# A change to a kernel

A Trainium2 kernel in raw Bass. Each change is traced through the code before it is run; then its result is given, and at the end why.

## The inputs

From the reference program:

~~~python
D_MODEL = 1024
BATCH = 1
SEQ = 1024
DEPTH = 1
CHUNK = 64
Q_BLOCK = 128
PLE_DIM = 256
D_FF = 4 * D_MODEL
EPS = 1e-6
GLA_HEADS = 4
GLA_DK = D_MODEL // 16
GLA_DV = D_MODEL // 8
GLA_GATE_RANK = 16
GLA_TAU = 16.0
GLA_WIDTH = GLA_HEADS * GLA_DV
MLA_HEADS = 8
MLA_NOPE = 64
MLA_ROPE = 32
MLA_V = 64
MLA_QK = MLA_NOPE + MLA_ROPE
MLA_Q_RANK = 256
MLA_KV_RANK = 128
MLA_WIDTH = MLA_HEADS * MLA_V
ROPE_THETA = 10000.0
D_MIX = GLA_WIDTH + MLA_WIDTH
IN_SPLITS = (GLA_HEADS * GLA_DK, GLA_HEADS * GLA_DK, GLA_WIDTH, GLA_GATE_RANK,
             GLA_WIDTH, MLA_Q_RANK, MLA_KV_RANK, MLA_ROPE)
D_IN = (GLA_HEADS * GLA_DK * 2 + GLA_WIDTH * 2 + GLA_GATE_RANK
        + MLA_Q_RANK + MLA_KV_RANK + MLA_ROPE)
POOL_WINDOWS = (2, 4, 8, 16)
N_POOL_GROUPS = len(POOL_WINDOWS)
POOL_WIDTH = D_MODEL // 2
POOL_GC = POOL_WIDTH // N_POOL_GROUPS
HEAD_DIM = 64
N_Q_HEADS = (D_MODEL // 2) // HEAD_DIM
N_KV_HEADS = 2
GROUP = N_Q_HEADS // N_KV_HEADS
WINDOW = 128
BLOCK = 128
def setup_inputs(seed=0):
    out = dict(first_inputs(seed))
    for name, value in second_inputs(seed + 1).items():
        if name != "x":
            out[name + "_2"] = value
    return out
def setup_inputs(seed=0):
    import zlib
    import numpy as np
    out = dict(_drawn_inputs(seed))
    spreads = {}
    factors = {'gla_gate_b': 2.89,
     'mla_q_norm': 6.879,
     'mla_kv_norm': 3.632,
     'qk_norm_q': 6.492,
     'qk_norm_k': 6.408,
     'ple_norm': 14.731,
     'b_ple_gate': 14.937,
     'b_in_2': 4.556,
     'attn_sinks_2': 8.0,
     'gla_gate_w2': 3.274,
     'gla_out_norm': 3.25}
    for name, (base, spread) in spreads.items():
        noise = np.random.default_rng([zlib.crc32(name.encode()), seed]).standard_normal(out[name].shape)
        drawn = base * np.exp(spread * noise) if base else spread * noise
        out[name] = __import__('jax').numpy.asarray(drawn.astype(out[name].dtype))
    for name, factor in factors.items():
        out[name] = (out[name] * factor).astype(out[name].dtype)
    return out
~~~

## The kernel

This version passes the check below. Parts that the changes do not touch are left out, as marked.

~~~python
import math
from contextlib import ExitStack
import concourse.bass as bass
import numpy as np
from concourse import mybir
F32 = mybir.dt.float32
F32R = mybir.dt.float32r
I32 = mybir.dt.int32
ACT = mybir.ActivationFunctionType
ALU = mybir.AluOpType
AX_X = mybir.AxisListType.X
P = 128
S = 1024
D = 1024
DT = D // P
HALF = 512
WIN = S // P
EPS = 1e-6
CHUNK = 64
GH, GDK, GDV, GRANK = 4, 64, 128, 16
NCH = S // CHUNK
MH, NOPE, ROPE, QKD = 8, 64, 32, 96
LEVELS = [32, 16, 8, 4, 2, 1]
PIECES = [(qt, c0, min((qt + 1) * P - c0, HALF)) for qt in range(WIN) for c0 in range(0, (qt + 1) * P, HALF)]
PIECES_T = [(half, kt, max(half * HALF, kt * P), (half + 1) * HALF - max(half * HALF, kt * P))
            for half in range(2) for kt in range(4 * half + 4)]
HD, NQ, NKV = 64, 8, 2
POOL_W = (2, 4, 8, 16)
NEG = -1e30
B_PP, B_WIN, B_WOUT, B_MLP1 = 0, 2, 18, 26
# ... lines 31 to 36 left out
def build(nc, t):
    ctx = ExitStack()
    with ctx:
        base = (nc.sbuf_base + 31) // 32 * 32
        nc.bump_sbuf(int(207.75 * 1024) + base - nc.sbuf_base)
        def at(name, shape, kb, dt=F32):
            return nc.alloc_sbuf_tensor_at(name, shape, dt, offset=base + int(kb * 1024))
        def sem(name):
            return ctx.enter_context(nc.semaphore(name))
        XB, PB, QB_, WB, TB, RB, CB = 0, 32, 96, 160, 184, 192, 204
        X = at("X", [P, DT, S], XB)
        opP_hi, opP_lo = at("opP_hi", [P, DT, S], PB, F32R), at("opP_lo", [P, DT, S], PB + 32, F32R)
        opQ_hi, opQ_lo = at("opQ_hi", [P, DT, S], QB_, F32R), at("opQ_lo", [P, DT, S], QB_ + 32, F32R)
        w_stage = at("w_stage", [P, 2, 1024], WB)
        w_hi, w_lo = at("w_hi", [P, 2, 1024], WB + 8, F32R), at("w_lo", [P, 2, 1024], WB + 16, F32R)
        T = at("T", [P, 2, S], TB)
# ... lines 53 to 56 left out
        ident = at("ident", [P, P], CB + 0.5)
        col = at("col", [P, NCOL], CB + 1)
        small = at("small", [P, 64], CB + 1.5)
        eps_c, one_c, halfpi_c = small[:, 0:1], small[:, 1:2], small[:, 2:3]
        p_hi, p_lo = at("p_hi", [P, 2, S], QB_, F32R), at("p_lo", [P, 2, S], QB_ + 8, F32R)
        p_f = at("p_f", [P, 2, S], QB_ + 16)
        ppout = at("ppout", [P, DT, S], QB_ + 32)
        Z = at("Z", [P, 16, S], QB_)
# ... lines 65 to 71 stand in the diff
        lmask = at("lmask", [P, len(LEVELS), CHUNK], RB + 9.5, I32)
        SC = at("SC", [P, 2, 2, WIN, P], PB)
        ST8 = at("ST8", [P, 2, NCH, P], PB + 16)
        KDT = at("KDT", [P, WIN, 256], PB + 32)
        QX = at("QX", [P, 2, S], PB + 40)
        SQG = at("SQG", [P, 2, S], PB + 48)
        decay = small[:, 8:40]
        head_root = [KE[h // 2][:, h % 2, :] for h in range(GH)]
        head_gate = [E[:, 0, :], E[:, 1, :], Bc[:, 0, :], Bc[:, 1, :]]
        LSQ = at("LSQ", [P, 3, S], XB)
        LRT = at("LRT", [P, 2, S], XB + 16)
        QK = at("QK", [P, 2, 2, S], XB)
        SQ = at("SQ", [P, 2, S], XB + 16)
        SW = at("SW", [P, 2, S], XB + 24)
        RR = at("RR", [P, 2, S], PB)
        CT, SN = at("CT", [P, S], PB + 8), at("SN", [P, S], PB + 12)
        PT = at("PT", [P, 4, HALF], PB + 32)
        VA = at("VA", [P, 2, WIN, P], PB + 40)
# ... lines 90 to 93 left out
        mrow = at("mrow", [P, P], QB_ + 20.5)
        pos_i = at("pos_i", [P, S], XB + 28, I32)
        ang, kf, ki = at("ang", [P, S], PB + 56), at("kf", [P, S], PB + 60), at("ki", [P, S], XB + 24, I32)
        mx8 = small[:, 40:48]
        mxb = small[:, 48:52]
        Z2 = at("Z2", [P, 10, S], QB_)
        tabC, tabS = at("tabC", [P, S], QB_ + 40), at("tabS", [P, S], QB_ + 44)
        swq = at("swq", [P, 4, S], XB + 16)
# ... lines 102 to 112 stand in the diff
        icnt = at("icnt", [P, 4, 16], CB + 1.75)
        m8, e8, d8, r8 = (small[:, 48 + 0:56], small[:, 56:64], small[:, 8:16], small[:, 16:24])
        nm8 = small[:, 24:32]
        Xre = at("Xre", [P, DT, S], PB + 32)
        ps = ctx.enter_context(nc.psum_tensor("ps", [P, 8, HALF], F32))
        def banks(a, n):
            return ps[:, a:a + n, :].rearrange("p a b -> p (a b)")
        w_landed = [sem("w_landed0"), sem("w_landed1")]
        w_hi_done, w_lo_done = sem("w_hi_done"), sem("w_lo_done")
        mm_done, evac_done = sem("mm_done"), sem("evac_done")
        operand_hi, operand_ready = sem("operand_hi"), sem("operand_ready")
        sq_done, ssq_done, stat_done, r_done = sem("sq_done"), sem("ssq_done"), sem("stat_done"), sem("r_done")
        x_landed = [sem(f"x_landed{k}") for k in range(DT)]
        x_back = [sem("x_back0"), sem("x_back1")]
        p_landed, cst_landed, ones_set = sem("p_landed"), sem("cst_landed"), sem("ones_set")
        pp_mm, pp_evac, pp_spilled = sem("pp_mm"), sem("pp_evac"), sem("pp_spilled")
        act_step, dve_step, pool_step = sem("act_step"), sem("dve_step"), sem("pool_step")
        relu_sq = sem("relu_sq")
# ... lines 131 to 143 stand in the diff
            return ap.to_broadcast(shape)
        class Link:
            def __init__(self, eng, steps):
                self.eng, self.steps, self.n = eng, steps, 0
            def __call__(self, ins):
                ins.then_inc(self.steps, 1)
                self.n += 1
                self.eng.wait_ge(self.steps, self.n)
        def tile(ap, n):
            return ap[:, n, :] if isinstance(n, int) else ap[:, bass.ds(n, 1), :].rearrange("p a b -> p (a b)")
# ... lines 154 to 168 left out
        def _(sp):
            def load(b, turn, n, slot):
                if not (isinstance(b, int) and b < 2):
                    sp.wait_ge(w_lo_done, b - 1)
                sp.dma_start(w_stage[:, slot, :], t["w_stream"][bass.ds(b * P, P), :]).then_inc(w_landed[slot], 16)
# ... lines 174 to 176 left out
            sp.wait_ge(evac_done, B_WOUT)
            def head_weights(h, slot):
                if not isinstance(h, int) or h >= 2:
                    sp.wait_ge(m["job"], h * 12 - 20)
                sp.dma_start(wq_h[:, slot, :], t["w_uq"][bass.ds(h * P, P), :]).then_inc(m[f"w{slot}"], 16)
                sp.dma_start(wk_h[:, slot, :], t["w_uk"][bass.ds(h * P, P), :]).then_inc(m[f"w{slot}"], 16)
            def swap(h, slot):
                sp.wait_ge(m["nrm"], h * 2 + 2)
                if not isinstance(h, int) or h >= 1:
                    sp.wait_ge(m["rope"], h)
                sp.dma_start(SW[64:80, :, :], QK[80:96, slot, :, :]).then_inc(m["swap"], 16)
                sp.dma_start(SW[80:96, :, :], QK[64:80, slot, :, :]).then_inc(m["swap"], 16)
# ... lines 189 to 198 left out
            def residual(k, turn, slot):
                if not isinstance(k, int):
                    sp.wait_ge(x_back[slot], turn * 16)
                sp.dma_start(tile(X, k), t["xT"][bass.ds(k * P, P), :]).then_inc(x_back[slot], 16)
# ... lines 203 to 210 left out
        def _(pool):
            link = Link(pool, pool_step)
            pool.dma_start(col[:, :], t["cols"]).then_inc(cst_landed, 16)
            pool.dma_start(ident[:, :], t["ident"]).then_inc(cst_landed, 16)
# ... lines 215 to 219 left out
            pool.memset(one_c, 1.0).then_inc(ones_set, 1)
            pool.memset(halfpi_c, math.pi / 2).then_inc(ones_set, 1)
            pool.wait_ge(pp_evac, 8)
            pool.dma_start(t["pp_spill"].rearrange("(k p) n -> p k n", p=P), ppout[:, :, :]).then_inc(pp_spilled, 16)
            pool.wait_ge(ssq_done, 9)
            pool.dma_start(gw2[0:GRANK, :], t["gw2"]).then_inc(g["w2"], 16)
            pool.dma_start(lmask[:, :, :], t["lmask"]).then_inc(g["consts"], 16)
            pool.dma_start(dmask[:, :], t["dmask"]).then_inc(g["consts"], 16)
# ... lines 228 to 233 stand in the diff
            pool.wait_ge(g["gated"], GH)
            pool.dma_start(pos_i[64:96, :], t["positions"].partition_broadcast(ROPE)).then_inc(m["misc"], 16)
            pool.wait_ge(g["fin"], GH)
            pool.memset(QK[96:97, :, 1, :], -1.0).then_inc(m["consts"], 1)
            pool.wait_ge(m["consts"], 1)
            pool.memset(VA[:, 0, :, 64:128], 1.0).then_inc(m["consts"], 1)
            pool.wait_ge(m["consts"], 2)
            pool.memset(VA[:, 1, :, 0:64], 1.0).then_inc(m["consts"], 1)
            pool.wait_ge(m["consts"], 3)
            pool.memset(mrow[0:1, 0:64], 0.0).then_inc(m["consts"], 1)
            pool.wait_ge(m["consts"], 4)
            pool.memset(mrow[0:1, 64:128], NEG).then_inc(m["consts"], 1)
            pool.wait_ge(m["sin"], 2)
            with pool.Fori(0, MH) as h:
                pool.wait_ge(m["swap"], h * 32 + 32)
                pool.tensor_tensor(SW[64:96, :, :], SW[64:96, :, :], bc(SN[64:96, :].unsqueeze(1), [ROPE, 2, S]), ALU.mult)\
                    .then_inc(m["swn"], 1)
# ... lines 251 to 253 left out
            with pool.Fori(1, DT) as i:
                pool.wait_ge(pp_used, i)
                pool.wait_ge(pp_spilled, 16)
                pool.dma_start(T[:, 1, :], t["pp_spill"][bass.ds(i * P, P), :]).then_inc(pp_back, 16)
            pool.wait_ge(x_upd, DT)
            pool.dma_start(t["x_spill"].rearrange("(k p) n -> p k n", p=P), X[:, :, :]).then_inc(s["spill"], 16)
            pool.wait_ge(mm_done, B_WIN2)
            pool.dma_start(tabC[:, :], t["tabC"]).then_inc(s["consts"], 16)
            pool.dma_start(tabS[:, :], t["tabS"]).then_inc(s["consts"], 16)
            pool.dma_start(icnt[:, :, :], t["icnt"]).then_inc(s["consts"], 16)
            pool.wait_ge(r_done, 4)
            pool.dma_start(wpool[:, :, :], t["w_pool"]).then_inc(s["consts"], 16)
            pool.wait_ge(s["spill"], 16)
            pool.memset(kpad[:, 0:P], 0.0).then_inc(s["zero"], 1)
            pool.memset(vpad[:, 0, :], 0.0).then_inc(s["zero"], 1)
            pool.memset(swk[:, :], 0.0).then_inc(s["zero"], 1)
            pool.memset(swq[:, :, :], 0.0).then_inc(s["zero"], 1)
            pool.wait_ge(s["zero"], 4)
            for z, sw, tiles in ((8, swq[:, :, :], slice(4, 8)), (9, swk[:, :].unsqueeze(1), slice(8, 9))):
                pool.wait_ge(s["z"], z)
                for a in (0, 64):
                    for u, v in ((a, a + 8), (a + 8, a)):
                        pool.dma_start(sw[u:u + 8], Z2[v:v + 8, tiles, :]).then_inc(s["swap"], 16)
            pool.wait_ge(s["swap"], 128)
            pool.wait_ge(s["consts"], 64)
            for sw, n in ((swq[:, :, :], 4), (swk[:, :].unsqueeze(1), 1)):
                pool.tensor_tensor(sw, sw, bc(tabS[:, :].unsqueeze(1), [P, n, S]), ALU.mult).then_inc(s["swn"], 1)
            pool.wait_ge(s["pool"], 4)
            pool.dma_start(mask2[:, :, :], t["mask2"]).then_inc(s["consts"], 16)
            pool.wait_ge(mm_done, B_WO2)
# ... lines 284 to 293 left out
            pool.wait_ge(mm_done, B_MLP2 + 56)
# ... lines 295 to 301 left out
        def _(act):
# ... lines 303 to 308 left out
            def settle(done=ones_set, value=4):
                act.wait_ge(done, value)
# ... lines 311 to 440 left out
            act.sem_inc(m["exp"], 2)
# ... lines 442 to 469 left out
            def mlp(b0, hi, count0, last_group_steps):
                def up(gi):
                    def body(b, turn, n, slot, split_next=True):
# ... lines 473 to 476 left out
                        act.activation(tile(hi, n), T[:, slot, :], ACT.Copy).then_inc(operand_hi, 1)
# ... lines 478 to 523 left out
            for gi in range(4):
                act.wait_ge(s["pmm"], gi + 1)
                act.activation(X[:, gi, :], banks(2 * (gi % 2), 2), ACT.Copy,
                               scale=col[:, C_POOLS + gi:C_POOLS + gi + 1]).then_inc(s["y"], 1)
            for w in range(2):
                act.wait_ge(s["vtr"], w + 1)
                act.activation(vpad[:, 1 + 4 * w:5 + 4 * w, :].rearrange("p a b -> p (a b)"), ps[:, 4 + w, :], ACT.Copy)\
                   .then_inc(s["vtc"], 1)
            act.wait_ge(s["rope"], 2)
            act.wait_ge(r_done, 4)
            def blocks_in(n, slot):
                if not isinstance(n, int) or n >= 2:
                    act.wait_ge(s["qk"], n - 1)
                cols = bass.ds(n * P, P)
# ... lines 538 to 543 stand in the diff
                    act.wait_ge(s["tra"], n * 4)
                    act.wait_ge(s["den"], n)
                for h in range(NQ):
                    act.activation(P2[:, h, :], S2[:, h, :], ACT.Exp, bias=nm8[:, h:h + 1], accum_out=d8[:, h:h + 1])\
                       .then_inc(s["exp"], 1)
                act.activation(e8, m8, ACT.Exp).then_inc(s["exp"], 1)
            def attend(n, slot, more, blocks):
                for q in range(4):
                    act.wait_ge(s["tra"], n * 4 + (q + 1))
                    if q == 0:
                        act.wait_ge(s["pv"], n + 1)
                    act.activation(PT2[:, 2 * q:2 * q + 2, :, :].rearrange("p a b c -> p (a b c)"), ps[:, 4 + q % 2, :],
# ... lines 556 to 567 stand in the diff
            weights(0)
            with act.Fori(0, 3) as i:
                attend(i * 2, 0, True, True)
                attend(i * 2 + 1, 1, True, True)
            attend(6, 0, True, False)
            attend(7, 1, False, False)
            def split_y(k):
                if k == 0:
                    act.wait_ge(s["y"], 4)
                if k == 4:
                    act.wait_ge(s["otc"], 9)
                act.activation(opQ_hi[:, k, :], X[:, k, :], ACT.Copy).then_inc(operand_hi, 1)
            def merged(i, first):
                for j in range(2):
                    for q in range(3):
                        o = 3 * j + q
                        next_high(i * 6 + (B_MRG + o), i * 3 + (B_MRG + o) // 2, o % 2)
                        if first and o < 2:
# ... lines 586 to 595 left out
            for k in range(DT):
                act.wait_ge(s["mrg"], k + 2)
                if k == 0:
                    act.wait_ge(mm_done, B_WO2)
                act.activation(opQ_hi[:, k, :], X[:, k, :], ACT.Copy).then_inc(operand_hi, 1)
# ... lines 601 to 628 left out
        def _(v):
# ... lines 630 to 638 left out
            def low(hi, lo, src, count, n, cbase=None):
                v.wait_ge(operand_hi, n + (count + 1))
                h = tile(hi, n).bitcast(F32)
                if cbase is None:
                    ins = v.tensor_tensor(tile(lo, n), src, h, ALU.subtract)
                else:
                    ins = v.scalar_tensor_tensor(tile(lo, n), src, one(col, n + cbase), h, ALU.mult, ALU.subtract)
# ... lines 646 to 672 left out
            def win_step(b, turn, n, slot, split_next=True):
# ... lines 674 to 676 left out
                v.tensor_tensor(tile(Z, n), banks(2 * slot, 2), R[:, :], ALU.mult).then_inc(evac_done, 1)
# ... lines 678 to 683 left out
            for z in range(3):
                v.scalar_tensor_tensor(Z[:, z, :], Z[:, z, :], col[:, C_QN + z:C_QN + z + 1], LRT[:, z // 2, :],
                                       ALU.mult, ALU.mult).then_inc(m["lat"], 1)
            stream(v, B_WIN + 8, 4, win_step, 8)
            v.wait_ge(g["logit"], 2)
            for pr in range(2):
                v.tensor_scalar(KE[0][:, pr, :], banks(4 + 2 * pr, 2), col[:, C_GATEB + pr:C_GATEB + pr + 1], None,
                                ALU.add).then_inc(g["lin"], 1)
            stream(v, B_WIN + 12, 2, win_step, 12)
            v.wait_ge(g["soft"], 1)
            kef = KE[0][:, :, :].rearrange("p a b -> p (a b)")
            v.wait_ge(g["lin"], 2)
            link(v.scalar_tensor_tensor(kef, kef, 0.0, E[:, :, :].rearrange("p a b -> p (a b)"), ALU.min, ALU.subtract))
            v.wait_ge(m["lat"], 4)
            v.wait_ge(g["cum"], 1)
            for pr in range(2):
                v.tensor_tensor_scan(Bc[:, pr, :], reset[:, :], KE[0][:, pr, :], 0.0, ALU.mult, ALU.add).then_inc(g["cum"], 1)
            v.wait_ge(g["cum"], 3)
            v.sem_inc(g["cum"], 1)
            stream(v, B_WIN + 14, 2, win_step, 14)
            v.wait_ge(evac_done, B_WOUT)
            q_t, k_t = Z[:, 4:6, :], Z[:, 6:8, :]
# ... lines 706 to 708 left out
            v.wait_ge(g["exps"], 2)
            v.scalar_tensor_tensor(QX[:, :, :].rearrange("p a b -> p (a b)"), q_t.rearrange("p a b -> p (a b)"),
                                   GDK ** -0.5, E[:, :, :].rearrange("p a b -> p (a b)"), ALU.mult, ALU.mult)\
             .then_inc(g["states"], 1)
            v.wait_ge(g["states"], 1)
            v.tensor_tensor(Ef, bc(Bf[:, :, CHUNK - 1:CHUNK], chunks), Bf, ALU.subtract).then_inc(g["kdec"], 1)
            def diagonal(hf):
                v.wait_ge(g["lmm"], hf + 1)
                v.tensor_tensor(SC[:, hf, :, :, :].rearrange("p a w t -> p (a w) t"),
                                banks(4 * hf, 4).rearrange("p (x t) -> p x t", t=P),
                                bc(dmask[:, :].unsqueeze(1), [P, 2 * WIN, P]), ALU.mult).then_inc(g["lcp"], 1)
            v.wait_ge(g["consts"], 32)
            diagonal(0)
            v.wait_ge(g["exps"], 3)
            v.tensor_tensor(KE[0][:, :, :], k_t, E[:, :, :], ALU.mult).then_inc(g["kdec"], 1)
            diagonal(1)
            for pr in range(2):
                v.memset(ST8[:, pr, 0, :], 0.0).then_inc(g["states"], 1)
            def states(pr):
                v.wait_ge(g["upd"], pr + 1)
                for c in range(NCH - 1):
                    v.wait_ge(g["states"], 3 + pr * 15 + c if c else 3)
                    bank = 4 + 2 * (c % 2) + (c // 2) // 4
                    u = ps[:, bank, ((c // 2) % 4) * P:((c // 2) % 4 + 1) * P]
                    v.scalar_tensor_tensor(ST8[:, pr, c + 1, :], ST8[:, pr, c, :], decay[:, pr * NCH + c:pr * NCH + c + 1],
                                           u, ALU.mult, ALU.add).then_inc(g["states"], 1)
            def exponents(lv):
                size = LEVELS[lv]
                nodes = 2 * S // (2 * size)
                Bn = Bc[:, :, :].rearrange("p a b -> p (a b)").rearrange("p (n s l) -> p n s l", s=2, l=size)
                En = E[:, :, :].rearrange("p a b -> p (a b)").rearrange("p (n s l) -> p n s l", s=2, l=size)
                mid = bc(Bn[:, :, 0, size - 1:size], [P, nodes, size])
                if lv:
                    v.wait_ge(g["lk"], lv)
                else:
                    v.wait_ge(g["kdec"], 2)
                v.tensor_tensor(En[:, :, 1, :], Bn[:, :, 1, :], mid, ALU.subtract).then_inc(g["lexp"], 1)
# ... lines 746 to 770 stand in the diff
            states(0)
            for lv in range(len(LEVELS)):
                if lv < last:
                    exponents(lv + 1)
                merge(lv, 0)
                if lv < last:
                    factors(lv + 1)
                merge(lv, 1)
                if lv == 0:
                    states(1)
            for h in range(GH):
                gr = Z[:, 12 + h, :]
                v.wait_ge(g["sig"], h + 1)
                v.tensor_tensor(gr, gr, head_gate[h], ALU.mult).then_inc(g["gated"], 1)
# ... lines 785 to 798 left out
            for h in range(GH):
# ... lines 800 to 803 left out
                v.tensor_tensor(gr, gr, o, ALU.mult).then_inc(g["fin"], 1)
            def normalise(h, slot):
                v.wait_ge(m["rr"], h + 1)
                for a in range(2):
                    qk = QK[0:QKD, slot, a, :]
                    gain = col[0:QKD, C_QKQ + a:C_QKQ + a + 1]
                    v.scalar_tensor_tensor(qk, qk, gain, RR[0:QKD, a, :], ALU.mult, ALU.mult).then_inc(m["nrm"], 1)
            def rotate(h, slot):
                qk = QK[rows, slot, :, :]
                v.wait_ge(m["nrm"], h * 2 + 2)
                v.wait_ge(m["swap"], h * 32 + 32)
                if isinstance(h, int) and h == 0:
                    v.wait_ge(m["sin"], 2)
                v.tensor_tensor(qk, qk, bc(CT[rows, :].unsqueeze(1), [ROPE, 2, S]), ALU.mult).then_inc(m["angle"], 1)
                v.wait_ge(m["angle"], h + 2)
                v.wait_ge(m["swn"], h + 1)
                v.tensor_tensor(qk, qk, SW[rows, :, :], ALU.add).then_inc(m["rope"], 1)
            def maximum(h, u):
                qt, c0, width = PIECES[u]
                sc = ps[:, u % 2, 0:width]
                v.wait_ge(m["scores"], h * 12 + (u + 1))
                if c0 + width == (qt + 1) * P:
                    v.memset(sc[0:64, width - 64:width], NEG).then_inc(m["corner"], 1)
                    v.wait_ge(m["corner"], h * 8 + (qt + 1))
                dst = mx8[:, qt:qt + 1] if c0 == 0 else mxb[:, qt - 4:qt - 3]
                v.tensor_reduce(dst, sc, AX_X, ALU.max).then_inc(m["red"], 1)
            def output(h, n, slot, half):
                o, sums = slice(64 * slot, 64 * slot + 64), slice(64 - 64 * slot, 128 - 64 * slot)
                v.wait_ge(m["pv"], h * 12 + (8 if half == 0 else 16))
                v.wait_ge(m["ofree"], h * 2 + (2 + half))
                v.reciprocal(T[o, half, 0:HALF], ps[sums, 4 + half, :]).then_inc(m["inv"], 1)
                v.wait_ge(m["inv"], h * 2 + (1 + half))
                dst = Z[o, 8 + n, half * HALF:(half + 1) * HALF] if isinstance(n, int) else \
                    Z[o, bass.ds(n + 8, 1), half * HALF:(half + 1) * HALF].rearrange("p a b -> p (a b)")
                v.tensor_tensor(dst, ps[o, 4 + half, :], T[o, half, 0:HALF], ALU.mult).then_inc(m["ofree"], 1)
# ... lines 839 to 843 left out
                        v.sem_inc(m["mx"], 1)
# ... lines 845 to 847 left out
                v.tensor_tensor(mx8[:, 4:8], mx8[:, 4:8], mxb, ALU.max).then_inc(m["mx"], 1)
# ... lines 849 to 935 left out
            def gate_step(b, turn, n, slot, split_next=True):
# ... lines 937 to 942 left out
                v.tensor_tensor(T[:, 0, :], T[:, 0, :], T[:, 1, :], ALU.mult).then_inc(pp_used, 1)
# ... lines 944 to 951 left out
            v.wait_ge(mm_done, B_WIN2)
            def win2_step(b, turn, n, slot, split_next=True):
                if split_next:
                    next_low(b, turn, slot)
                v.wait_ge(mm_done, b + 1)
                v.tensor_tensor(tile(Z2, n), banks(2 * slot, 2), R[:, :], ALU.mult).then_inc(evac_done, 1)
            def pooled(gi):
# ... lines 959 to 961 left out
                src, step, slot = u, 1, 0
                while step < width:
                    dst = T[:, slot, :]
                    v.tensor_copy(dst[:, 0:step], src[:, 0:step]).then_inc(dve_step, 1)
                    link.n += 1
                    link(v.tensor_tensor(dst[:, step:S], src[:, step:S], src[:, 0:S - step], ALU.add))
                    src, step, slot = dst, step * 2, 1 - slot
# ... lines 969 to 976 left out
            for n in range(0, 10, 2):
                if n:
                    if n == 2:
                        v.wait_ge(s["consts"], 64)
# ... lines 981 to 983 left out
            v.wait_ge(s["swap"], 128)
            q_z = Z2[:, 4:8, :]
            v.wait_ge(s["z"], 9)
            v.tensor_tensor(Z2[:, 8, :], Z2[:, 8, :], tabC[:, :], ALU.mult).then_inc(dve_step, 1)
            link.n += 1
            link(v.tensor_tensor(q_z, q_z, bc(tabC[:, :].unsqueeze(1), [P, 4, S]), ALU.mult))
            v.wait_ge(s["swn"], 1)
            v.tensor_tensor(q_z, q_z, swq[:, :, :], ALU.add).then_inc(s["rope"], 1)
            v.wait_ge(s["swn"], 2)
            v.tensor_tensor(kpad[:, P:P + S], Z2[:, 8, :], swk[:, :], ALU.add).then_inc(s["rope"], 1)
            v.wait_ge(s["rope"], 2)
            v.wait_ge(s["consts"], 80)
            sink = col[:, C_SINK:C_SINK + NQ]
            def shift(n, first):
                v.wait_ge(s["qk"], n + 1)
                if not isinstance(n, int) or n >= 1:
                    v.wait_ge(s["exp"], n * 9)
                mk = mask2[:, 0 if first else 1, :]
                v.scalar_tensor_tensor(S2[:, :, :], banks(0, 4).rearrange("p (h k) -> p h k", k=256), HD ** -0.5,
                                       bc(mk.unsqueeze(1), [P, NQ, 256]), ALU.mult, ALU.add).then_inc(s["sc"], 1)
                v.wait_ge(s["sc"], n * 5 + 1)
                v.tensor_reduce(m8, S2[:, :, :], AX_X, ALU.max).then_inc(s["sc"], 1)
                v.wait_ge(s["sc"], n * 5 + 2)
                v.tensor_tensor(m8, m8, sink, ALU.max).then_inc(s["sc"], 1)
                v.wait_ge(s["sc"], n * 5 + 3)
                v.tensor_scalar(nm8, m8, -1.0, None, ALU.mult).then_inc(s["sc"], 1)
                v.wait_ge(s["sc"], n * 5 + 4)
# ... lines 1011 to 1034 stand in the diff
                    n = i * 2 + j
                    for q in range(2):
                        o = 3 * j + q
                        b = i * 6 + (B_MRG + o)
                        next_low(b, None, o % 2)
                        if first and o < 2:
                            for k in range(4 * o, 4 * o + 4):
                                low(opQ_hi, opQ_lo, X[:, k, :], O_Y, k)
                        v.wait_ge(mm_done, b + 1)
                        v.wait_ge(s["mrg"], n + 1)
                        v.tensor_tensor(T[:, q, :], banks(2 * (o % 2), 2), R[:, :], ALU.mult).then_inc(evac_done, 1)
# ... lines 1046 to 1048 left out
                    v.wait_ge(mm_done, b + 1)
                    v.wait_ge(s["sig"], n * 2 + 2)
                    v.tensor_tensor(T[:, 0, :], T[:, 0, :], banks(4, 2), ALU.mult).then_inc(s["ptmp"], 1)
                    v.tensor_tensor(T[:, 1, :], T[:, 1, :], banks(6, 2), ALU.mult).then_inc(s["ptmp"], 1)
                    v.wait_ge(s["ptmp"], n * 2 + 2)
                    v.sem_inc(evac_done, 1)
# ... lines 1055 to 1062 left out
            def wo2_step(b, turn, n, slot):
                next_low(b, turn, slot)
                v.wait_ge(mm_done, b + 1)
                v.tensor_copy(tile(X, n), banks(2 * slot, 2)).then_inc(evac_done, 1)
# ... lines 1067 to 1072 left out
            v.sem_inc(ssq_done, 9)
            def scaled(k):
                v.scalar_tensor_tensor(X[:, k, :], X[:, k, :], col[:, C_MIXPOST + k:C_MIXPOST + k + 1], R[:, :],
                                       ALU.mult, ALU.mult).then_inc(s["scaled"], 1)
# ... lines 1077 to 1082 left out
            def down2():
# ... lines 1084 to 1088 left out
                v.wait_ge(mm_done, B_END)
                v.tensor_tensor(X[:, 7, :], X[:, 7, :], banks(2, 2), ALU.add).then_inc(evac_done, 1)
# ... lines 1091 to 1100 left out
        def _(pe):
# ... lines 1102 to 1134 left out
            for b in range(2):
# ... lines 1136 to 1145 left out
                pe.sem_inc(mm_done, 1)
# ... lines 1147 to 1159 left out
            pe.wait_ge(m["ln"], 2)
            pe.wait_ge(g["w2"], 16)
            for pr in range(2):
# ... lines 1163 to 1165 left out
                mm.then_inc(g["logit"], 1)
            stream(pe, B_WIN + 8, 6, w_in)
            pe.wait_ge(g["lin"], 2)
            pe.wait_ge(evac_done, B_WIN + 12)
            for w in range(WIN):
                if w >= 2:
                    pe.wait_ge(g["trc"], w - 1)
                for f in range(4):
                    mm = pe.transpose(ps[:, 4 + w % 2, f * P:(f + 1) * P], Z[:, 8 + f, w * P:(w + 1) * P], ident[:, :])
                mm.then_inc(g["tr"], 1)
            stream(pe, B_WIN + 14, 2, w_in)
            def scores(bank, par, k_src, q_src, width):
                r = slice(64 * par, 64 * par + 64)
                for pr in range(2):
                    for w in range(WIN):
                        at_ = (pr * WIN + w) * width
                        mm = pe.matmul(banks(bank, 2 * width // 64)[:, at_:at_ + width], k_src(r, pr, w), q_src(r, pr, w),
                                       start=True, stop=True)
                return mm
            pe.wait_ge(evac_done, B_WOUT)
            pe.wait_ge(g["trc"], WIN)
            for par in range(2):
                scores(4 * par, par, lambda r, pr, w: Z[r, 6 + pr, w * P:(w + 1) * P],
                       lambda r, pr, w: Z[r, 4 + pr, w * P:(w + 1) * P], P).then_inc(g["lmm"], 1)
            pe.wait_ge(g["kdec"], 2)
            pe.wait_ge(g["lcp"], 1)
            for w in range(WIN):
                if w >= 2:
                    pe.wait_ge(g["trc"], WIN + w - 1)
                for pr in range(2):
                    mm = pe.transpose(ps[:, w % 2, pr * P:(pr + 1) * P], KE[0][:, pr, w * P:(w + 1) * P], ident[:, :])
                mm.then_inc(g["tr"], 1)
            pe.wait_ge(g["trc"], 2 * WIN)
            pe.wait_ge(g["lcp"], 2)
            def updates(pr):
                for c in range(NCH):
                    toks = slice(64 * (c % 2), 64 * (c % 2) + 64)
                    bank = 4 + 2 * (c % 2) + (c // 2) // 4
                    for hp in range(2):
                        h = 2 * pr + hp
                        mm = pe.matmul(ps[64 * hp:64 * hp + 64, bank, ((c // 2) % 4) * P:((c // 2) % 4 + 1) * P],
                                       KDT[toks, c // 2, h * 64:(h + 1) * 64], VT[toks, c // 2, h * P:(h + 1) * P],
                                       start=True, stop=True)
# ... lines 1209 to 1222 stand in the diff
            pe.wait_ge(g["lcp"], 2 + 2 * len(LEVELS))
            pe.wait_ge(g["states"], 3 + 30)
            def outputs(h):
                pr, r = h // 2, slice(64 * (h % 2), 64 * (h % 2) + 64)
                for w in range(WIN):
                    dst = banks(2 * h, 2)[:, w * P:(w + 1) * P]
                    pe.matmul(dst, VT[:, w, h * P:(h + 1) * P], SC[:, h % 2, pr, w, :], start=True, stop=False)
                    for x in range(2):
                        c = 2 * w + x
                        mm = pe.matmul(dst[:, 64 * x:64 * x + 64], ST8[r, pr, c, :], QX[r, pr, c * 64:(c + 1) * 64],
# ... lines 1233 to 1247 left out
            pe.wait_ge(g["ln"], GH)
# ... lines 1249 to 1251 left out
            def make(h, slot, j):
                bank, cols = 6 + j % 2, slice(j % 2 * HALF, (j % 2 + 1) * HALF)
                job(h * 12 + j)
                if j == 0:
                    pe.wait_ge(m[f"w{slot}"], (h - slot) * 16 + 32)
                    if not isinstance(h, int) or h >= 1:
                        pe.wait_ge(m["st"], h * 12 - 11)
                        pe.wait_ge(m["pv"], h * 12 - 8)
# ... lines 1260 to 1275 left out
            def scores_of(h, slot, u):
                qt, c0, width = PIECES[u]
                if u == 0:
                    pe.wait_ge(m["rope"], h + 1)
                pe.wait_ge(m["red"], h * 12 + (u + 1))
                pe.matmul(ps[:, u % 2, 0:width], QK[0:QKD, slot, 0, qt * P:(qt + 1) * P],
                          QK[0:QKD, slot, 1, c0:c0 + width], start=True, stop=True).then_inc(m["scores"], 1)
            def maxima(h, more, r):
                g = h * 12 + (12 + (10 if more else 0) + r)
                job(g)
                pe.wait_ge(m["mx"], h * 2 + (r + 1))
# ... lines 1287 to 1289 left out
            def scores_t(h, slot, more, u):
                half, kt, q0, width = PIECES_T[u]
# ... lines 1292 to 1300 left out
            def values(h, slot, u):
                half, kt, q0, width = PIECES_T[u]
# ... lines 1303 to 1308 left out
            def head(h, slot, more):
                if isinstance(h, int) and h == 0:
                    pe.wait_ge(m["consts"], 5)
# ... lines 1312 to 1323 left out
            pe.sem_inc(m["st"], 1)
            pe.sem_inc(m["pv"], 4)
# ... lines 1326 to 1328 left out
            pe.sem_inc(m["job"], 2)
# ... lines 1330 to 1334 left out
            pe.wait_ge(m["exp"], 12 * MH + 2)
# ... lines 1336 to 1353 left out
            for gi in range(4):
# ... lines 1355 to 1360 left out
                mm.then_inc(s["pmm"], 1)
            pe.wait_ge(s["z"], 10)
            for w in range(2):
                for x in range(4):
                    mm = pe.transpose(ps[:, 4 + w, x * P:(x + 1) * P], Z2[:, 9, (4 * w + x) * P:(4 * w + x + 1) * P], ident[:, :])
                mm.then_inc(s["vtr"], 1)
            pe.wait_ge(s["vtc"], 2)
            pe.wait_ge(s["zero"], 2)
            pe.wait_ge(s["y"], 4)
            def scores2(n, slot):
                pe.wait_ge(s["blk"], n * 2 + 2)
                if not isinstance(n, int) or n >= 1:
                    pe.wait_ge(s["sc"], n * 5 - 4)
                for par in range(2):
                    for i in range(4):
                        h = 4 * par + i
# ... lines 1377 to 1419 stand in the diff
                    for q in range(2):
                        o = 3 * j + q
                        b = i * 6 + (B_MRG + o)
                        dense(opP_hi, opP_lo, None)(b, None, None, o % 2)
                    o = 3 * j + 2
                    b = i * 6 + (B_MRG + o)
                    pe.wait_ge(w_lo_done, b + 1)
                    pe.wait_ge(s["mrg"], i * 2 + (j + 1))
                    product(4, o % 2, wcols, opQ_hi, opQ_lo, range(4), lambda k: O_Y + k + 1)
                    product(6, o % 2, lambda x: wcols(x + 4), opQ_hi, opQ_lo, range(4, 8), lambda k: O_Y + k + 1)\
                        .then_inc(mm_done, 1)
            stream(pe, B_WO2, 8, dense(opQ_hi, opQ_lo, lambda k: O_WO2 + k + 1))
            statistic(4)
            def first_up(up):
# ... lines 1434 to 1445 left out
                pe.sem_inc(stat_done, 1)
                mm.then_inc(mm_done, 1)
# ... lines 1448 to 1451 left out
def _layout(i):
    c = np.ascontiguousarray
    f = {k: np.asarray(v) for k, v in i.items()}
    def blocks(w):
        k, n = w.shape
        return w.reshape(k // P, P, n // P, P).transpose(2, 1, 0, 3).reshape(n // P * P, k // P * P)
    w_in = f["w_in"][0]
    q, k, v, low, r, cq, ckv, kr = np.split(w_in, np.cumsum([256, 256, 512, 16, 512, 256, 128]), axis=1)
    z = np.zeros((D, 48), np.float32)
    misc = np.concatenate([low, z, kr, z[:, :32]], axis=1)
    wp = f["w_ple_proj"][0]
    pp = [wp[:, b * 512:(b + 1) * 512].reshape(2, P, 4, P).transpose(1, 2, 0, 3).reshape(P, 1024) for b in range(2)]
    w_out = f["w_out"][0]
    w_out = np.concatenate([w_out[512:], w_out[:512]], axis=0)
    def mlp(up, down):
        u, out = blocks(up), []
        for gi in range(4):
            out += [u[gi * 1024:(gi + 1) * 1024], blocks(down[gi * 1024:(gi + 1) * 1024])]
        return out
# ... lines 1471 to 1477 stand in the diff
    stream = np.concatenate(
        pp + [blocks(np.concatenate([cq, ckv, misc, q, k, v, r], axis=1)), blocks(w_out)]
        + mlp(f["w_mlp_up"][0], f["w_mlp_down"][0]) + [blocks(f["w_ple_gate"][0])]
        + [blocks(np.concatenate([w2[:, :512], q2, w2[:, 1024:1280]], axis=1))] + merge
        + [blocks(f["w_out_2"][0])] + mlp(f["w_up_2"][0], f["w_down_2"][0]), axis=0)
    def vec(a):
        a = a.reshape(-1)
        if a.size % P:
            a = np.concatenate([a, np.zeros(P - a.size % P, a.dtype)])
        return a.reshape(-1, P).T
    b2 = f["b_in_2"][0]
    bq = b2[512:1024].reshape(2, 4, 64).transpose(1, 0, 2).reshape(-1)
    cols = np.concatenate(
# ... lines 1491 to 1497 left out
    lmask = np.zeros((P, len(LEVELS), CHUNK), np.int32)
    for lv, size in enumerate(LEVELS):
# ... lines 1500 to 1536 left out
~~~

## The check

Each version is built for the chip and then run in the instruction-level simulator with its race detector on. The run must end, and the outputs must be finite and agree with the reference within bounds. A version can fail by a data race, a semaphore race, a deadlock, NaN or inf, wrong values, a read of memory that it has not written, or a refusal by the build. The simulator fills memory that was never written with NaN and refuses most reads of bytes that still belong to an earlier tile.

## Change 1, to the kernel above

~~~diff
--- before.py
+++ after.py
@@ -65,7 +65,7 @@
         VT = at("VT", [P, WIN, 512], XB)
         Bc, E = at("Bc", [P, 2, S], XB + 16), at("E", [P, 2, S], XB + 24)
         KE = [at("KE0", [P, 2, S], TB), at("KE1", [P, 2, S], QB_ + 32)]
-        QE = [at("QE0", [P, S], QB_ + 40), at("QE1", [P, S], QB_ + 44)]
+        QE = [at("QE0", [P, 2, WIN, 2, CHUNK], QB_ + 40), at("QE1", [P, 2, WIN, 2, CHUNK], PB + 48)]
         reset = at("reset", [P, S], RB + 4)
         gw2 = at("gw2", [P, 256], RB + 8)
         dmask = at("dmask", [P, P], RB + 9)
@@ -102,11 +102,12 @@
         swk = at("swk", [P, S], QB_ + 48)
         kpad = at("kpad", [P, P + S], QB_ + 52)
         vpad = at("vpad", [P, WIN + 1, P], QB_ + 56.5)
-        O2 = at("O2", [P, 512], QB_ + 61)
         S2 = at("S2", [P, NQ, 256], QB_)
         P2 = at("P2", [P, NQ, 256], QB_ + 8)
         PT2 = at("PT2", [P, NQ, 2, P], QB_ + 40)
+        DG = at("DG", [P, NQ, P], QB_ + 16)
         kb2 = at("kb2", [P, 2, 256], QB_ + 48)
+        vb2 = at("vb2", [P, 2, 2, P], QB_ + 61)
         mask2 = at("mask2", [P, 2, 256], TB)
         qb2 = at("qb2", [P, 2, 4, P], RB + 8)
         wpool = at("wpool", [P, 4, P], RB + 4)
@@ -131,13 +132,13 @@
         pp_back, gated, pp_used, x_upd = sem("pp_back"), sem("gated"), sem("pp_used"), sem("x_upd")
         y_stored = sem("y_stored")
         g = {n: sem("gla_" + n) for n in (
-            "consts", "w2", "logit", "lin", "soft", "cum", "exps", "kdec", "ln", "tr", "trc", "upd", "states",
+            "consts", "w2", "zero", "logit", "lin", "soft", "cum", "exps", "kdec", "ln", "tr", "trc", "upd", "states",
             "lexp", "lq", "lk", "lmm", "lcp", "out", "oraw", "sq", "nst", "rn", "sig", "gated", "fin")}
         m = {n: sem("mla_" + n) for n in (
             "w0", "w1", "wv", "misc", "consts", "stat", "r", "lat", "angle", "sin", "job", "jev", "sq", "rr", "nrm",
             "swap", "swn", "rope", "scores", "corner", "red", "mx", "st", "exp", "pv", "inv", "ofree", "krot", "ln")}
         s = {n: sem("swa_" + n) for n in (
-            "consts", "z", "pool", "ptmp", "pmm", "y", "vtr", "vtc", "zero", "swap", "rope", "swn", "blk", "qk", "sc", "mx",
+            "consts", "z", "pool", "ptmp", "pmm", "y", "vtr", "vtc", "zero", "swap", "rope", "swn", "blk", "vb", "qk", "sc", "mx",
             "exp", "den", "tra", "tca", "pv", "on", "otr", "otc", "spill", "sig", "mrg", "mt", "sqsum", "scaled")}
         fin, x2_spilled = sem("fin"), sem("x2_spilled")
         def bc(ap, shape):
@@ -228,6 +229,10 @@
             pool.wait_ge(stat_done, 1)
             link(pool.memset(reset[:, :], 1.0))
             pool.memset(reset[:, :].rearrange("p (c k) -> p c k", k=CHUNK)[:, :, 0:1], 0.0).then_inc(g["cum"], 1)
+            pool.wait_ge(g["tr"], WIN)
+            pool.memset(QE[0][:, :, :, :, :], 0.0).then_inc(g["zero"], 1)
+            pool.wait_ge(mm_done, B_WOUT)
+            pool.memset(QE[1][:, :, :, :, :], 0.0).then_inc(g["zero"], 1)
             pool.wait_ge(evac_done, B_WOUT)
             pool.dma_start(wv_m[:, :], t["w_uv"]).then_inc(m["wv"], 16)
             pool.dma_start(freq[64:96, :], t["freq"]).then_inc(m["misc"], 16)
@@ -538,6 +543,10 @@
                 settle()
                 act.activation(qb2[:, slot, :, :], Z2[:, 4:8, cols], ACT.Copy).then_inc(s["blk"], 1)
                 act.activation(kb2[:, slot, :], kpad[:, bass.ds(n * P, 2 * P)], ACT.Copy).then_inc(s["blk"], 1)
+                if not isinstance(n, int) or n >= 2:
+                    act.wait_ge(s["pv"], n)
+                settle()
+                act.activation(vb2[:, slot, :, :], vpad[:, bass.ds(n, 2), :], ACT.Copy).then_inc(s["vb"], 1)
             def weights(n):
                 act.wait_ge(s["mx"], n + 1)
                 if not isinstance(n, int) or n >= 1:
@@ -556,12 +565,12 @@
                                    ACT.Copy).then_inc(s["tca"], 1)
                 if more:
                     weights(n + 1)
+                act.wait_ge(s["pv"], n + 2)
+                settle()
+                act.activation(X[:, 4:8, bass.ds(n * P, P)], ps[:, 6 + slot, :].rearrange("p (a b) -> p a b", a=4), ACT.Copy)\
+                   .then_inc(s["otc"], 1)
                 if blocks:
                     blocks_in(n + 2, slot)
-                act.wait_ge(s["otr"], n + 2)
-                settle()
-                act.activation(X[:, 4:8, bass.ds(n * P, P)], ps[:, 6, :].rearrange("p (a b) -> p a b", a=4), ACT.Copy)\
-                   .then_inc(s["otc"], 1)
             act.sem_inc(s["otc"], 1)
             blocks_in(0, 0)
             blocks_in(1, 1)
@@ -746,25 +755,32 @@
                 v.tensor_tensor(En[:, :, 0, :], mid, Bn[:, :, 0, :], ALU.subtract).then_inc(g["lexp"], 1)
             def factors(lv):
                 size = LEVELS[lv]
-                En = E[:, :, :].rearrange("p a b -> p (a b)").rearrange("p (n s l) -> p n s l", s=2, l=size)
-                qn = q_t.rearrange("p a b -> p (a b)").rearrange("p (n s l) -> p n s l", s=2, l=size)
                 v.wait_ge(g["exps"], 4 + lv)
                 if lv == 0:
                     v.wait_ge(g["tr"], 2 * WIN)
                 if lv >= 2:
-                    v.wait_ge(g["lmm"], 2 * lv)
-                v.scalar_tensor_tensor(QE[lv % 2][:, :].rearrange("p (n l) -> p n l", l=size), qn[:, :, 1, :],
-                                       GDK ** -0.5, En[:, :, 1, :], ALU.mult, ALU.mult).then_inc(g["lq"], 1)
-                v.tensor_tensor(KE[lv % 2][:, :, :], k_t, E[:, :, :], ALU.mult).then_inc(g["lk"], 1)
-            def merge(lv, par):
+                    v.wait_ge(g["lmm"], 1 + lv)
+                else:
+                    v.wait_ge(g["zero"], 2)
+                for par in range(2):
+                    r = slice(64 * par, 64 * par + 64)
+                    dst = QE[lv % 2][r, :, :, par, :].rearrange("p a w t -> p (a w) t").rearrange("p x (n l) -> p x n l", l=size)
+                    qh = q_t[r].rearrange("p a b -> p (a b)").rearrange("p (x n s l) -> p x n s l", x=2 * WIN, s=2, l=size)
+                    eh = E[r, :, :].rearrange("p a b -> p (a b)").rearrange("p (x n s l) -> p x n s l", x=2 * WIN, s=2, l=size)
+                    v.scalar_tensor_tensor(dst, qh[:, :, :, 1, :], GDK ** -0.5, eh[:, :, :, 1, :], ALU.mult, ALU.mult)\
+                     .then_inc(g["lq"], 1)
+                left = lambda ap: ap.rearrange("p a b -> p (a b)").rearrange("p (n s l) -> p n s l", s=2, l=size)[:, :, 0, :]
+                v.tensor_tensor(left(KE[lv % 2][:, :, :]), left(k_t), left(E[:, :, :]), ALU.mult).then_inc(g["lk"], 1)
+            def merge(lv, pr):
                 size = LEVELS[lv]
-                v.wait_ge(g["lmm"], 3 + 2 * lv + par)
-                v.wait_ge(g["lcp"], 2 + 2 * lv + par)
-                right = SC[:, par, :, :, :].rearrange("p b w t -> p (b w) t").rearrange(
-                    "p x (n s l) -> p x n s l", s=2, l=size)[:, :, :, 1, :]
-                msk = bc(lmask[:, lv:lv + 1, :].rearrange("p a (n l) -> p a n l", l=size), [P, 2 * WIN, CHUNK // size, size])
-                v.copy_predicated(right, msk, banks(2 * par, 2).rearrange("p (x n l) -> p x n l", x=2 * WIN, l=size))\
-                 .then_inc(g["lcp"], 1)
+                v.wait_ge(g["lmm"], 3 + lv)
+                v.wait_ge(g["lcp"], 2 + 2 * lv + pr)
+                right = SC[:, :, pr, :, :].rearrange("p b w (n s l) -> p b w n s l", s=2, l=size)[:, :, :, :, 1, :]
+                msk = lmask[:, lv, :].rearrange("p (n l) -> p n l", l=size)
+                src = banks(2 * pr, 2).rearrange("p (w b n l) -> p b w n l", w=WIN, b=2, l=size)
+                for par in range(2):
+                    ins = v.copy_predicated(right[:, par], bc(msk.unsqueeze(1), [P, WIN, CHUNK // size, size]), src[:, par])
+                ins.then_inc(g["lcp"], 1)
             last = len(LEVELS) - 1
             exponents(0)
             factors(0)
@@ -1011,24 +1027,19 @@
                 v.tensor_tensor(m8, sink, m8, ALU.subtract).then_inc(s["mx"], 1)
             def reciprocals(n):
                 v.wait_ge(s["exp"], n * 9 + 9)
-                if not isinstance(n, int) or n >= 1:
-                    v.wait_ge(s["on"], n)
                 v.tensor_tensor(r8, d8, e8, ALU.add).then_inc(s["sc"], 1)
                 v.wait_ge(s["sc"], n * 5 + 5)
                 v.reciprocal(r8, r8).then_inc(s["den"], 1)
-            def output2(n):
                 v.wait_ge(s["den"], n + 1)
-                v.wait_ge(s["pv"], n + 2)
-                v.wait_ge(s["otr"], n + 1)
-                v.tensor_tensor(O2[:, :].rearrange("p (h d) -> p h d", d=HD), ps[:, 7, :].rearrange("p (h d) -> p h d", d=HD),
-                                bc(r8.unsqueeze(2), [P, NQ, HD]), ALU.mult).then_inc(s["on"], 1)
+                if not isinstance(n, int) or n >= 1:
+                    v.wait_ge(s["tra"], n * 4)
+                v.tensor_tensor(DG[:, :, :], bc(ident[:, :].unsqueeze(1), [P, NQ, P]), bc(r8.unsqueeze(2), [P, NQ, P]),
+                                ALU.mult).then_inc(s["on"], 1)
             shift(0, True)
             reciprocals(0)
             with v.Fori(0, 7) as i:
                 shift(i + 1, False)
-                output2(i)
                 reciprocals(i + 1)
-            output2(7)
             v.sem_inc(s["mrg"], 1)
             def merged(i, first):
                 for j in range(2):
@@ -1209,14 +1220,15 @@
                 mm.then_inc(g["upd"], 1)
             updates(0)
             for lv in range(len(LEVELS)):
-                pe.wait_ge(g["lq"], lv + 1)
+                pe.wait_ge(g["lq"], 2 * lv + 2)
                 pe.wait_ge(g["lk"], lv + 1)
-                for par in range(2):
+                for pr in range(2):
                     if lv:
-                        pe.wait_ge(g["lcp"], 1 + 2 * lv + par)
-                    scores(2 * par, par, lambda r, pr, w: KE[lv % 2][r, pr, w * P:(w + 1) * P],
-                           lambda r, pr, w: QE[lv % 2][r, pr * HALF + w * 64:pr * HALF + (w + 1) * 64], 64)\
-                        .then_inc(g["lmm"], 1)
+                        pe.wait_ge(g["lcp"], 1 + 2 * lv + pr)
+                    for w in range(WIN):
+                        mm = pe.matmul(banks(2 * pr, 2)[:, w * P:(w + 1) * P], KE[lv % 2][:, pr, w * P:(w + 1) * P],
+                                       QE[lv % 2][:, pr, w, :, :], start=True, stop=True)
+                mm.then_inc(g["lmm"], 1)
                 if lv == 0:
                     pe.wait_ge(g["states"], 18)
                     updates(1)
@@ -1377,43 +1389,34 @@
                         mm = pe.matmul(banks(0, 4)[:, h * 256:(h + 1) * 256], qb2[64 * par:64 * par + 64, slot, i, :],
                                        kb2[64 * par:64 * par + 64, slot, :], start=True, stop=True)
                 mm.then_inc(s["qk"], 1)
-            def outputs_t(n):
-                pe.wait_ge(s["on"], n + 1)
-                pe.wait_ge(s["otc"], n + 1)
-                for f in range(4):
-                    mm = pe.transpose(ps[:, 6, f * P:(f + 1) * P], O2[:, f * P:(f + 1) * P], ident[:, :])
-                mm.then_inc(s["otr"], 1)
             def attend(n, slot, first, more):
                 if more:
                     scores2(n + 1, 1 - slot)
-                if not first:
-                    outputs_t(n - 1)
-                pe.wait_ge(s["exp"], n * 9 + 9)
+                pe.wait_ge(s["on"], n + 1)
                 for q in range(4):
                     if not first or q >= 2:
                         pe.wait_ge(s["tca"], n * 4 + (q - 1))
                     for x in range(4):
-                        mm = pe.transpose(ps[:, 4 + q % 2, x * P:(x + 1) * P], P2[:, 2 * q + x // 2, x % 2 * P:(x % 2 + 1) * P],
-                                          ident[:, :])
+                        h, kt = 2 * q + x // 2, x % 2
+                        mm = pe.matmul(ps[:, 4 + q % 2, x * P:(x + 1) * P], P2[:, h, kt * P:(kt + 1) * P], DG[:, h, :],
+                                       start=True, stop=True)
                     mm.then_inc(s["tra"], 1)
                 pe.wait_ge(s["tca"], n * 4 + 4)
-                if not first:
-                    pe.wait_ge(s["on"], n)
-                for h in range(NQ):
+                pe.wait_ge(s["vb"], n + 1)
+                if not isinstance(n, int) or n >= 2:
+                    pe.wait_ge(s["otc"], n - 1 + 1)
+                for grp in range(2):
                     for kt in range(2):
-                        mm = pe.matmul(ps[:, 7, h * HD:(h + 1) * HD], PT2[:, h, kt, :],
-                                       vpad[:, bass.ds(n + kt, 1), (h // 4) * HD:(h // 4 + 1) * HD].rearrange("p a b -> p (a b)"),
-                                       start=(kt == 0), stop=(kt == 1))
+                        mm = pe.matmul(ps[64 * grp:64 * grp + 64, 6 + slot, :], vb2[:, slot, kt, 64 * grp:64 * grp + 64],
+                                       PT2[:, 4 * grp:4 * grp + 4, kt, :], start=(kt == 0), stop=(kt == 1))
                 mm.then_inc(s["pv"], 1)
             pe.sem_inc(s["pv"], 1)
-            pe.sem_inc(s["otr"], 1)
             scores2(0, 0)
             attend(0, 0, True, True)
             with pe.Fori(0, 3) as i:
                 attend(i * 2 + 1, 1, False, True)
                 attend(i * 2 + 2, 0, False, True)
             attend(7, 1, False, False)
-            outputs_t(7)
             pe.wait_ge(s["sc"], 40)
             with pe.Fori(0, 4) as i:
                 for j in range(2):
@@ -1471,7 +1474,8 @@
     w2 = f["w_in_2"][0]
     q2 = w2[:, 512:1024].reshape(D, 2, 4, 64).transpose(0, 2, 1, 3).reshape(D, 512)
     gates = blocks(w2[:, 1280:])
-    br = blocks(np.concatenate([f["w_branch_pool_2"][0], f["w_branch_attn_2"][0]], axis=0))
+    attn = f["w_branch_attn_2"][0].reshape(2, 4, 64, D).transpose(1, 0, 2, 3).reshape(512, D)
+    br = blocks(np.concatenate([f["w_branch_pool_2"][0], attn], axis=0))
     merge = []
     for n in range(8):
         merge += [gates[n * P:(n + 1) * P], gates[(8 + n) * P:(9 + n) * P], br[n * P:(n + 1) * P]]
~~~

### Trace

1. Hunks in order.
 - a: QE0 grows to `[P, 2, WIN, 2, CHUNK]` (8 KiB) at QB_+40; QE1 moves to PB+48.
 - b: O2 goes; DG `[P, NQ, P]` is placed at QB_+16, vb2 at QB_+61.
 - c: semaphores `g["zero"]`, `s["vb"]` are added.
 - d: Pool gains two memsets of QE.
 - e: `blocks_in` gains a vb2 copy.
 - f: ACT `attend` takes its result from bank 6+slot under `pv`, ahead of `blocks_in`.
 - g: `factors` and `merge` are reshaped per head parity and per pr.
 - h: `output2` goes; `reciprocals` writes DG.
 - i: the PE level loop uses K=128 matmuls and one `lmm` increment per level.
 - j: PE `attend` multiplies P2 by DG and writes the values transposed; `outputs_t` and `otr` go.
 - k: `_layout` permutes the attention branch rows.

2. QE placement. QE0 covers QB_+40..48, which is Z tiles 10 and 11. Are the v tiles still needed when Pool clears it? `pool.wait_ge(g["tr"], WIN)` follows the eighth window's transposes of `Z[:, 8 + f, ...]`, their last reader. QE1 covers PB+48..56, inside opP_lo. `pool.wait_ge(mm_done, B_WOUT)` follows every w_in product. SQG shares those bytes, but its name belongs to the squares of the output stage; the exact lines are left out. Before the first write, `factors` waits `g["zero"]` ≥ 2 at lv 0 and 1. The memsets need only PE progress that does not depend on them, so no cycle arises here.

3. GLA counts. The diagonal gives `lmm` = 2; each level now adds one, so level lv ends at 3+lv. `factors(lv)` for lv ≥ 2 overwrites the buffers of level lv-2, which ended at lv+1; the code waits `1 + lv`. `merge` waits `3 + lv`. `lq` gains two per level, and PE waits 2, 4, ..., 12. For `lcp`, merge(lv-1, pr) ends at 2+2(lv-1)+pr+1 = 1+2lv+pr, exactly PE's wait before reusing banks 2pr and 2pr+1. All agree at lv 0, 3 and 5.

4. GLA shapes, with size 32. `dst` is [64, 16, 2, 32]; `qh[:, :, :, 1, :]` has x=16, n=2, l=32. The matmul contracts 128 partitions; the rows of the other parity are zero in block b, so columns b*64.. hold head 2*pr+b. In `merge`, the source order (w b n l) matches that output, and `right[:, par]` is [P, 8, 2, 32]. Start partitions are 0 or 64 for all operands alike, so there is no mixed-quadrant pair.

5. Only the left halves of KE are now written. What do the right halves hold? KE0 holds the full product `k_t * E` from the kdec step, and KE1 lies over Z tiles 8 and 9, which are written v values. Both are finite. They feed only output rows whose source token is in a right half. The lines filling `lmask` are left out, but the old code put meaningless factors in those rows too, so the mask must exclude them for the earlier version to have passed. No NaN arises.

6. DG placement. `DG = at("DG", [P, NQ, P], QB_ + 16)` takes 8*128*4 = 4096 bytes: QB_+16..20 KiB. `Z2 = at("Z2", [P, 10, S], QB_)` has 4 KiB tiles, so tile 4 is QB_+16..20, exactly the same bytes. Is tile 4 dead by then? S2 and P2 lie over tiles 0 to 3, which are done with. But `q_z = Z2[:, 4:8, :]` holds the rotated queries, and `blocks_in` runs `act.activation(qb2[:, slot, :, :], Z2[:, 4:8, cols], ACT.Copy)` inside the loop, for n = 2 to 7. Tile 4 is live.

7. First trips. ACT: blocks_in(0), blocks_in(1), weights(0). DVE: shift(0), then reciprocals(0), which waits `exp` ≥ 9 and writes all 1024 columns of DG. That is after blocks 0 and 1 were copied, so those are intact. From then on tile 4 holds diag(1/denominator) rather than queries. ACT attend(0) runs weights(1), waits `s["pv"]` ≥ 2, copies bank 6, then blocks_in(2), which reads `Z2[:, 4, 256:384]`: the DG block of head 2. The query rows of tile 4 (one head in each half of the partitions) are wrong for blocks 2 to 7.

8. Is there also an unordered pair? In trip i=0 the DVE runs shift(1), then reciprocals(1). Its DG write waits `exp` ≥ 18, `den` ≥ 2 and `tra` ≥ 4. `exp` = 18 comes from weights(1), which ACT issues before blocks_in(2); `tra` = 4 comes from PE attend(0). None of these follows ACT's read in blocks_in(2). In the other direction, that read waits `qk` ≥ 1 and `pv` ≥ 2, both met by PE work of block 0, and nothing from DG(1). So the VectorE write of DG(1) and the ScalarE read of Z2 tile 4 are ordered neither way. The Trainium skill's overview says engines are independent and synchronise only through semaphores; none joins these two. The middle trip is the same: DG(n+1) against blocks_in(n+2), up to n = 5.

9. Remaining places.
 - DG reuse: `tra` ≥ 4n means PE has read DG(n-1).
 - Bank 6+slot: `otc` ≥ n with one preset means copies 0..n-2 are done.
 - PT2 reuse: `pv` ≥ n+1 at q = 0.
 - vb2 slot: `pv` ≥ n covers values of block n-2.
 - The last trip ends with `otc` = 9, as `split_y` waits.
 - `sc` stays five per block, 40 in all.
 - Values land at partition 64*grp+d and tile 4+hh for head 4*grp+hh, matching the permuted `attn` rows.
 - The two group halves lie in different quadrants of one bank, so each `start` clears only its own bits.
 - The zeroed `vpad[:, 0, :]` reaches ACT through `zero`, `swn`, `rope`.
 - ACT reads vpad after its own copies wrote it; `settle` stands between, and the lines after its printed wait are left out, so this is not judged.

10. Weighing. The GLA half closes on its counts and shapes. The attention half puts DG on live queries. Two effects follow: the values from block 2 on would be wrong on every schedule, and the DG(1) write against the blocks_in(2) read is unordered on every schedule. The second would be met during the run, in the first trip of the loop, before any output is compared, and the race detector is on. The expected result is a data race between VectorE's DG write and ScalarE's read of `Z2[:, 4:8, cols]`, with wrong values as the alternative if it were not flagged.

Verdict before the run: it fails with a data race (chance of passing: 3 in 100).

### Result

The version read memory that it had not written, or went out of bounds.

~~~text
RuntimeError: Attempt to read data for sbuf tensor KE1_74 (id: 31) accessed memory that's potentially conflicting with
  - Z_69 (line 43, 
~~~

## Trying a fix

The message, cut after "line 43", refuses a read of KE1 because bytes in it still belong to Z. KE1 and Z tiles 8 and 9 both cover QB_+32..40. Through `left(...)`, `factors(1)` writes only the left half of each node, but PE reads all of `KE[lv % 2][:, pr, ...]`; the right halves are still v values. Step 5 saw those bytes but asked only whether they are finite. The full product must be written again. KE0 was filled by the kdec step. Steps 6 to 8 show another overlay fault: DG lies on live Z2 tile 4. Tile 8 at QB_+32 is free once `rope` is 2, and PE finishes with DG before `low` writes there. The new vb2 copy also reads ACT's own vpad writes; a wait on `vtc` orders that whatever `settle` holds.

~~~diff
--- before.py
+++ after.py
@@ -106,5 +106,5 @@
         P2 = at("P2", [P, NQ, 256], QB_ + 8)
         PT2 = at("PT2", [P, NQ, 2, P], QB_ + 40)
-        DG = at("DG", [P, NQ, P], QB_ + 16)
+        DG = at("DG", [P, NQ, P], QB_ + 32)
         kb2 = at("kb2", [P, 2, 256], QB_ + 48)
         vb2 = at("vb2", [P, 2, 2, P], QB_ + 61)
@@ -535,4 +535,5 @@
                 act.activation(vpad[:, 1 + 4 * w:5 + 4 * w, :].rearrange("p a b -> p (a b)"), ps[:, 4 + w, :], ACT.Copy)\
                    .then_inc(s["vtc"], 1)
+            act.wait_ge(s["vtc"], 2)
             act.wait_ge(s["rope"], 2)
             act.wait_ge(r_done, 4)
@@ -770,6 +771,5 @@
                     v.scalar_tensor_tensor(dst, qh[:, :, :, 1, :], GDK ** -0.5, eh[:, :, :, 1, :], ALU.mult, ALU.mult)\
                      .then_inc(g["lq"], 1)
-                left = lambda ap: ap.rearrange("p a b -> p (a b)").rearrange("p (n s l) -> p n s l", s=2, l=size)[:, :, 0, :]
-                v.tensor_tensor(left(KE[lv % 2][:, :, :]), left(k_t), left(E[:, :, :]), ALU.mult).then_inc(g["lk"], 1)
+                v.tensor_tensor(KE[lv % 2][:, :, :], k_t, E[:, :, :], ALU.mult).then_inc(g["lk"], 1)
             def merge(lv, pr):
                 size = LEVELS[lv]
~~~

The full product gives every byte of KE1 to KE1 before PE reads it, and `lk` still gains one per level. DG takes 4 KiB at QB_+32..36, below PT2 at QB_+40, with its last Z2 readers already awaited by DVE. The `vtc` wait asks for increments ACT has already issued, so it adds no cycle. The remaining risk is in left-out lines, and in the pair of `copy_predicated` calls that share one `lcp` increment. Chance of passing: 80 in 100.

The patched version passed the check.

The run confirms the three hunks together, none of them alone; the patched version was not run on a chip. Writing the full product again matters for level 1 only: afterwards the right halves are KE1's own bytes, and KE0 was whole already. The patch cures the refused read, but gives up the left-half write at all six levels. DG leaves live queries, and no other printed place needs mending.

## Why change 1 failed

The deciding rule is the check's own: most reads of bytes still belonging to an earlier tile are refused, this one among them. In the kernel before the change, `v.tensor_tensor(KE[lv % 2][:, :, :], k_t, ...)` protected the read.

On a chip (not run), this fault alone should leave the output unharmed: the stale columns are finite and reach only rows that the mask, whose filling lines are left out, already had to drop.

The trace in hindsight. Step 5 went wrong. It closed on "No NaN arises", which answers only the never-written half of the check. Ownership of the bytes was not tested, although the check as printed also refuses bytes of an earlier tile.

Step 10 carried this over: "The GLA half closes on its counts and shapes" passes over ownership. It expected a data race in the attention half, which was not the result: the level loop runs well before that half.

The overlap of DG with Z2 tile 4 in steps 6 to 8 is sound arithmetic, but the failing run stopped earlier, so its form as a failure was not seen.

Step 9 left ACT's read of vpad unjudged, because the lines after the printed wait of `settle` are left out; that wait is on `ones_set` by default, which says nothing of `vtc`. The patched version waits `vtc` itself, and no run shows whether that wait was needed.

To carry over. When a change narrows a write to part of a buffer that overlays another tensor, compare the columns written under the new name with the columns still read, and apply the checker's ownership rule even where the stale values are finite and masked away.
